# Output-projection scheduling: three output projections issued during the last window-attention units, with the residual add split from the projection step

A Trainium2 kernel in raw Bass, reviewed for correctness before it was run.

## The reference

~~~python
import jax, jax.numpy as jnp
from jax import lax
import numpy as np
D_MODEL = 1024
BATCH = 1
SEQ = 1024
DEPTH = 2
CHUNK = 64
N_META = 16
HEAD_DIM = 64
SB_HEADS = D_MODEL // 2 // HEAD_DIM
SWA_Q_HEADS = D_MODEL // 2 // HEAD_DIM
SWA_KV_HEADS = SWA_Q_HEADS // 4
SWA_GROUP = SWA_Q_HEADS // SWA_KV_HEADS
SWA_WINDOW = 128
WINDOW_CHUNKS = SWA_WINDOW // CHUNK
SB_BLOCK = 128
ROPE_THETA = 10000.0
NORM_EPS = 1e-6
SB_WIDTH = SB_HEADS * HEAD_DIM
SWA_Q_WIDTH = SWA_Q_HEADS * HEAD_DIM
SWA_KV_WIDTH = SWA_KV_HEADS * HEAD_DIM
D_MIX = SB_WIDTH + SWA_Q_WIDTH
D_IN = 4 * SB_WIDTH + 2 * SWA_Q_WIDTH + 2 * SWA_KV_WIDTH
kernel_name = "hybrid_stickbreak_swa_sink_meta"
def rmsnorm(x, g):
    xf = x.astype(jnp.float32)
    y = xf * lax.rsqrt(jnp.mean(xf * xf, axis=-1, keepdims=True) + NORM_EPS)
    return (y * g.astype(jnp.float32)).astype(x.dtype)
def rope(x, pos):
    half = HEAD_DIM // 2
    inv = jnp.power(ROPE_THETA, -jnp.arange(half, dtype=jnp.float32) / half)
    ang = pos.astype(jnp.float32)[:, None] * inv[None, :]
    cos = jnp.cos(ang)[None, :, None, :]
    sin = jnp.sin(ang)[None, :, None, :]
    xf = x.astype(jnp.float32)
    x1, x2 = xf[..., :half], xf[..., half:]
    return jnp.concatenate([x1 * cos - x2 * sin, x2 * cos + x1 * sin], axis=-1).astype(x.dtype)
def stick_breaking_attention(q, k, v):
    B, L = q.shape[0], q.shape[1]
    S = L - N_META
    scale = HEAD_DIM ** -0.5
    qf = q.astype(jnp.float32) * scale
    kf = k.astype(jnp.float32)
    vf = v.astype(jnp.float32)
    def block(q_start, nq):
        nk = q_start + nq
        z = jnp.einsum('bqhd,bkhd->bhqk', qf[:, q_start:nk], kf[:, :nk])
        t = q_start + jnp.arange(nq)
        s = jnp.arange(nk)
        causal = s[None, :] < t[:, None]
        log_beta = jax.nn.log_sigmoid(z)
        log_1m = jnp.where(causal, log_beta - z, 0.0)
        tail = lax.cumsum(log_1m, axis=3, reverse=True) - log_1m
        a = jnp.where(causal, jnp.exp(log_beta + tail), 0.0)
        return jnp.einsum('bhqk,bkhd->bqhd', a, vf[:, :nk])
    outs = [block(0, N_META)]
    outs += [block(N_META + i * SB_BLOCK, SB_BLOCK) for i in range(S // SB_BLOCK)]
    return jnp.concatenate(outs, axis=1).reshape(B, L, SB_WIDTH)
def _softmax_with_sink(logits, sink):
    sink_col = jnp.broadcast_to(sink, logits.shape[:-1] + (1,))
    return jax.nn.softmax(jnp.concatenate([logits, sink_col], axis=-1), axis=-1)[..., :-1]
def _band(xc):
    n = xc.shape[1]
    pad_tail = [(0, 0)] * (xc.ndim - 2)
    parts = [jnp.pad(xc, [(0, 0), (w, 0)] + pad_tail)[:, :n] for w in range(WINDOW_CHUNKS - 1, -1, -1)]
    return jnp.concatenate(parts, axis=2)
def sliding_window_gqa(q, k, v, sinks):
    B, L = q.shape[0], q.shape[1]
    S = L - N_META
    n = S // CHUNK
    scale = HEAD_DIM ** -0.5
    qf = q.astype(jnp.float32).reshape(B, L, SWA_KV_HEADS, SWA_GROUP, HEAD_DIM) * scale
    kf = k.astype(jnp.float32)
    vf = v.astype(jnp.float32)
    sink = sinks.astype(jnp.float32).reshape(SWA_KV_HEADS, SWA_GROUP)
    qm, qr = qf[:, :N_META], qf[:, N_META:]
    km, kr = kf[:, :N_META], kf[:, N_META:]
    vm, vr = vf[:, :N_META], vf[:, N_META:]
    s_mm = jnp.einsum('bqhgd,bkhd->bhgqk', qm, km)
    p_mm = _softmax_with_sink(s_mm, sink[None, :, :, None, None])
    o_m = jnp.einsum('bhgqk,bkhd->bqhgd', p_mm, vm)
    qc = qr.reshape(B, n, CHUNK, SWA_KV_HEADS, SWA_GROUP, HEAD_DIM)
    kb = _band(kr.reshape(B, n, CHUNK, SWA_KV_HEADS, HEAD_DIM))
    vb = _band(vr.reshape(B, n, CHUNK, SWA_KV_HEADS, HEAD_DIM))
    s_band = jnp.einsum('bnqhgd,bnkhd->bhgnqk', qc, kb)
    key_shift = WINDOW_CHUNKS - 1 - jnp.arange(WINDOW_CHUNKS * CHUNK) // CHUNK
    valid = jnp.arange(n)[:, None] >= key_shift[None, :]
    s_band = jnp.where(valid[:, None, :], s_band, -jnp.inf)
    s_meta = jnp.einsum('bnqhgd,bkhd->bhgnqk', qc, km)
    p = _softmax_with_sink(jnp.concatenate([s_meta, s_band], axis=-1),
                           sink[None, :, :, None, None, None])
    o_r = (jnp.einsum('bhgnqk,bkhd->bnqhgd', p[..., :N_META], vm)
           + jnp.einsum('bhgnqk,bnkhd->bnqhgd', p[..., N_META:], vb))
    o_r = o_r.reshape(B, S, SWA_KV_HEADS, SWA_GROUP, HEAD_DIM)
    return jnp.concatenate([o_m, o_r], axis=1).reshape(B, L, SWA_Q_WIDTH)
def hybrid_layer(h, pos, norm_g, w_in, w_out, sinks):
    B, L = h.shape[0], h.shape[1]
    u = rmsnorm(h, norm_g)
    proj = jnp.einsum('bld,de->ble', u, w_in)
    widths = [SB_WIDTH] * 4 + [SWA_Q_WIDTH, SWA_KV_WIDTH, SWA_KV_WIDTH, SWA_Q_WIDTH]
    splits = np.cumsum(widths)[:-1].tolist()
    sb_q, sb_k, sb_v, sb_g, sw_q, sw_k, sw_v, sw_g = jnp.split(proj, splits, axis=-1)
    sb_o = stick_breaking_attention(sb_q.reshape(B, L, SB_HEADS, HEAD_DIM),
                                    sb_k.reshape(B, L, SB_HEADS, HEAD_DIM),
                                    sb_v.reshape(B, L, SB_HEADS, HEAD_DIM))
    sb_o = sb_o * jax.nn.silu(sb_g.astype(jnp.float32))
    qr = rope(sw_q.reshape(B, L, SWA_Q_HEADS, HEAD_DIM), pos)
    kr = rope(sw_k.reshape(B, L, SWA_KV_HEADS, HEAD_DIM), pos)
    sw_o = sliding_window_gqa(qr, kr, sw_v.reshape(B, L, SWA_KV_HEADS, HEAD_DIM), sinks)
    sw_o = sw_o * jax.nn.silu(sw_g.astype(jnp.float32))
    mix = jnp.concatenate([sb_o, sw_o], axis=-1).astype(h.dtype)
    return h + jnp.einsum('ble,ed->bld', mix, w_out)
def setup_inputs(seed: int = 0) -> dict:
    key = jax.random.key(seed)
    ks = jax.random.split(key, 7)
    f32 = jnp.float32
    x = jax.random.normal(ks[0], (BATCH, SEQ, D_MODEL), f32)
    meta_tokens = jax.random.normal(ks[1], (N_META, D_MODEL), f32)
    norm_g = 1.0 + 0.02 * jax.random.normal(ks[2], (DEPTH, D_MODEL), f32)
    w_in = jax.random.normal(ks[3], (DEPTH, D_MODEL, D_IN), f32) * D_MODEL ** -0.5
    w_out = jax.random.normal(ks[4], (DEPTH, D_MIX, D_MODEL), f32) * D_MIX ** -0.5
    sinks = 0.5 * jax.random.normal(ks[5], (DEPTH, SWA_Q_HEADS), f32)
    final_norm_g = 1.0 + 0.02 * jax.random.normal(ks[6], (D_MODEL,), f32)
    return {"x": x, "meta_tokens": meta_tokens, "norm_g": norm_g, "w_in": w_in,
            "w_out": w_out, "sinks": sinks, "final_norm_g": final_norm_g}
def reference(x, meta_tokens, norm_g, w_in, w_out, sinks, final_norm_g):
    B = x.shape[0]
    meta = jnp.broadcast_to(meta_tokens.astype(x.dtype)[None], (B, N_META, D_MODEL))
    h = jnp.concatenate([meta, x], axis=1)
    pos = jnp.arange(h.shape[1], dtype=jnp.int32)
    for l in range(DEPTH):
        h = hybrid_layer(h, pos, norm_g[l], w_in[l], w_out[l], sinks[l])
    return rmsnorm(h, final_norm_g)[:, N_META:]
_drawn_inputs = setup_inputs
def setup_inputs(seed=0):
    import zlib
    import numpy as np
    out = dict(_drawn_inputs(seed))
    spreads = {}
    factors = {'norm_g': 4.528, 'sinks': 64.0, 'final_norm_g': 7.493}
    for name, (base, spread) in spreads.items():
        noise = np.random.default_rng([zlib.crc32(name.encode()), seed]).standard_normal(out[name].shape)
        drawn = base * np.exp(spread * noise) if base else spread * noise
        out[name] = __import__('jax').numpy.asarray(drawn.astype(out[name].dtype))
    for name, factor in factors.items():
        out[name] = (out[name] * factor).astype(out[name].dtype)
    return out
~~~

## The kernel before

This version passed the check below.

Parts that the change does not touch are left out, as marked.

~~~python
from contextlib import ExitStack
import numpy as np
import concourse.bass as bass
from concourse import mybir
F32 = mybir.dt.float32
F32R = mybir.dt.float32r
ACT = mybir.ActivationFunctionType
ALU = mybir.AluOpType
AX = mybir.AxisListType
DEPTH, D, SEQ, META = 2, 1024, 1024, 16
L = META + SEQ
HD = 64
PAIRS = 4
KT = D // 128
BLOCKS = 1 + SEQ // 128
DIN = 3328
SCALE = HD ** -0.5
EPS = 1e-6
CHUNKS = [(0, 400), (400, 384), (784, 256)]
IN_TILES = DIN // 128
TILES = IN_TILES + KT
Z_RING, T_RING, PT_RING, O_RING = 2, 2, 5, 2
P_RING, P_SLOT = 3, 688
REST_RING = 3
def q_start(b):
    return 0 if b == 0 else META + 128 * (b - 1)
def n_queries(b):
    return META if b == 0 else 128
def chunk_of(token):
    return max(c for c in range(3) if CHUNKS[c][0] <= token)
def key_segments(b):
    nk = META + 128 * b
    n = -(-nk // 512)
    step = -(-nk // (8 * n)) * 8
    cuts = list(range(0, nk, step)) + [nk]
    return [(cuts[i], cuts[i + 1]) for i in reversed(range(len(cuts) - 1))]
def tile_order():
    order = []
    for p in range(PAIRS):
        v, q, k, g = ("v", p, 1024 + 128 * p), ("q", p, 128 * p), ("k", p, 512 + 128 * p), ("g", p, 1536 + 128 * p)
        order += [v, g, q, k] if p == 0 else [v, q, k, g]
    order += [("sv", 0, 2688), ("sk", 0, 2560)]
    for kind, s in (("sq", 0), ("sq", 1), ("sg", 0), ("sg", 1), ("sq", 2), ("sq", 3), ("sg", 2), ("sg", 3)):
        order.append((kind, s, (2048 if kind == "sq" else 2816) + 64 * s))
    return order
ORDER = tile_order()
TILE_OF = {(kind, p): j for j, (kind, p, _) in enumerate(ORDER)}
WEIGHT = dict(Z=1.0, T=0.6, R=0.0, AV=0.6, AV_rest=0.15, SZ=0.7, SD=0.0, ST=0.4, SAV=1.0, gate=0.0, split=0.0)
OUT_ORDER = [4, 5, 6, 7, 2, 3, 0, 1]
META_UNIT = 8
UNITS = [(hp, r) for hp in range(2) for r in (0, META_UNIT, 1, 2, 3, 4, 5, 6, 7)]
HALF = len(UNITS) // 2
def unit_chunk(r):
    return 0 if r == META_UNIT else chunk_of(META + 128 * r)
def units_until(hp, c):
    return 1 + max(n for n, (h, r) in enumerate(UNITS) if h == hp and unit_chunk(r) == c)
def rope_tile(kind, s):
    return 0 if kind == "sk" else 1 + s
def layer_steps():
    def proj(kind, p):
        j = TILE_OF[kind, p]
        return [[("proj", j, c)] for c in range(2)] + [[("proj", j, 2)] + ([("split_w", j + 2)] if j + 2 < TILES else [])]
    def sb_unit(p):
        v, q, k, g = (proj(kind, p) for kind in "vqkg")
        v[2].append(("shift_v", p))
        q[0].append(("turn_v", p, 0))
        q[1] += [("turn_v", p, 1), ("turn_v", p, 2)]
        if p == 0:
            start = [("norm", 1, 0), ("high", 1, 0), ("low", 1, 0)] + v[0] + [("norm", 2, 0)] + g[0]
            start += [("high", 2, 0), ("low", 2, 0)]
            return [start, v[1] + g[1], v[2] + g[2]] + q + k
        return v + q + k + g
    def delayed(tasks):
        out = [list(task) for task in tasks] + [[], []]
        for i, task in enumerate(tasks):
            for step in task:
                if step[0] == "proj" and ORDER[step[1]][0] in ("sk", "sq"):
                    e = rope_tile(*ORDER[step[1]][:2])
                    out[i + 1].append(("rope_add", e, step[2]))
                    out[i + 2] += [("rope_high", e, step[2]), ("rope_low", e, step[2])]
        return out
    def swa_fill():
        tasks = proj("sv", 0) + proj("sk", 0) + proj("sq", 0) + proj("sq", 1)
        tasks[3] += [("turn_sv", 0), ("turn_sv", 1), ("turn_sv", 2)]
        tasks[4] += [("turn_sv", 3), ("turn_sv", 4)]
        for kind, s in (("sg", 0), ("sg", 1), ("sq", 2), ("sq", 3), ("sg", 2), ("sg", 3)):
            tasks += proj(kind, s)
        return delayed(tasks)
    def lagged(turn, value):
# ... lines 90 to 92 left out
    def sb_attention(p):
# ... lines 94 to 105 left out
            out.append(("R", p, b))
            for i, part in enumerate(values):
                out += ahead[-(-i * len(ahead) // len(values)):-(-(i + 1) * len(ahead) // len(values))] + part
        return [(WEIGHT[step[0]], step) for step in out]
    def swa_attention(first, last):
        out = []
        for n in range(first, last):
            out += [("ST", n, part) for part in (("main", "meta") if UNITS[n][1] != META_UNIT else ("meta",))]
            if n + 2 < len(UNITS):
                out.append(("SZ", n + 2))
            out += lagged([], [("SAV", n)])
            if n + 1 < len(UNITS):
                out.append(("SD", n + 1))
        return [(WEIGHT[step[0]], step) for step in out]
    def merge(weighted, fill, lead, pace=1.0):
        total, at, n, out = sum(w for w, _ in weighted), 0.0, 0, []
        for w, step in weighted:
            out.append(step)
            at += w
            while n < len(fill) and (n + lead) * total <= at * len(fill) * pace:
                out += fill[n]
                n += 1
        for rest in fill[n:]:
            out += rest
        return out
    waiting = []
    flat = lambda tasks: [step for task in tasks for step in task]
    steps = [("split_w", 0), ("split_w", 1)] + flat(sb_unit(0))
    window = swa_fill()
    for p in range(PAIRS):
        fill = sb_unit(p + 1) if p + 1 < PAIRS else window[:12]
        steps += merge(sb_attention(p), fill, 0.5)
    steps += [("SZ", 0)] + window[12] + lagged([], []) + window[13] + [("SZ", 1), ("SD", 0)] + flat(window[14:18])
    steps += merge(swa_attention(0, HALF), window[18:24], 0.3, 1.5)
    late = merge(swa_attention(HALF, len(UNITS)), window[24:], 0.5, 1.5) + lagged([], [])
    for n, (hp, r) in enumerate(UNITS):
        c = unit_chunk(r)
        if hp == 1 and n + 1 == units_until(1, c):
            at = max(late.index(("SAV", n)), late.index(("proj", TILE_OF["sg", 3], c))) + 1
            late[at:at] = [("gate", c), ("split", c, 2)]
    for c in range(3):
        at = late.index(("proj", TILE_OF["sg", 3], c)) + 1
        late[at:at] = [("split", c, 0), ("split", c, 1)]
    steps += late
    outs = [(i, c) for i in range(KT - 2) for c in range(3)] + [(i, c) for c in range(3) for i in (KT - 2, KT - 1)]
    waiting_sum = []
    for i, c in outs:
        j = IN_TILES + i
        steps += [("proj", j, c), ("square", i, c)]
        waiting_sum.append(("sum", i, c))
        keep = 0 if i == KT - 1 else 1
        while len(waiting_sum) > keep:
            step = waiting_sum.pop(0)
            steps += [step] if step[1] else []
        if c == 2 and j + 2 < TILES:
            steps.append(("split_w", j + 2))
        if (i, c) == (KT - 2, 1):
            steps += [("norm", 0, 1), ("high", 0, 1)]
        if (i, c) == (KT - 1, 1):
            steps.append(("low", 0, 1))
    return steps
STEPS = layer_steps()
def ring_uses():
    proj, z, turn, pt, av = {}, {}, {}, {}, {}
    np_, nz, nt, npt, nav = 0, 0, 0, 0, 0
    pt_left = {}
    proj_read, turn_read, pt_filled = [], [], []
    copies, v_parts = 0, 0
    h_at, sum_at = {}, {}
    for step in STEPS:
        kind = step[0]
        if kind == "proj":
            proj[step] = np_
            np_ += 1
            if step[1] >= IN_TILES:
                h_at[step[1] - IN_TILES, step[2]] = len(h_at) + 1
                proj_read.append(("h_ready", len(h_at)))
            else:
                tile, p, _ = ORDER[step[1]]
                e = p + PAIRS if tile == "sg" else p
                if tile in ("sk", "sq"):
                    name, e = "raw_in", rope_tile(tile, p)
# ... lines 188 to 198 left out
        elif kind in ("T", "ST", "turn_v", "turn_sv"):
# ... lines 200 to 208 left out
            if kind in ("T", "ST"):
                pt[step] = npt
                npt += 1
        elif kind in ("AV", "AV_rest", "SAV"):
            av[step] = nav
            if kind == "AV":
                for h in range(2):
                    pt_left[pt["T", step[1], step[2], h, step[3]]] = nav
            elif kind == "SAV":
                for part in ("main", "meta"):
                    if ("ST", step[1], part) in pt:
                        pt_left[pt["ST", step[1], part]] = nav
            nav += 1
    totals = dict(proj=np_, z=nz, turn=nt, pt=copies, av=nav)
    return proj, z, turn, pt, av, pt_left, proj_read, turn_read, pt_filled, h_at, sum_at, totals
(PROJ_AT, Z_AT, TURN_AT, PT_AT, AV_AT, PT_LEFT, PROJ_READ, TURN_READ, PT_FILLED, H_AT, SUM_AT,
 PER_LAYER) = ring_uses()
LAST_BLOCK = [max(b for b in range(BLOCKS) if q_start(b) < a + width) for a, width in CHUNKS]
LAST_TURN = {}
# ... lines 228 to 232 left out
SCANS = sum(len(key_segments(b)) for b in range(BLOCKS))
# ... lines 234 to 241 left out
SPLITS = [step for step in STEPS if step[0] == "split"]
def split_count(c, part, parts):
    at = SPLITS.index(("split", c, part))
    return sum(step[2] in parts for step in SPLITS[:at + 1])
def value_slot(c):
# ... lines 247 to 252 left out
OUT_BY_ACT = 4
OUT_COPIES = [(i + 1 + min(i + 1, OUT_BY_ACT), max(0, i + 1 - OUT_BY_ACT)) for i in range(BLOCKS - 1)]
V_META = 25
SPLIT_ROWS = [slice(0, 4), slice(4, 6), slice(6, 8)]
DVE_LINKS = 2 * 3 * (1 + PAIRS) + 5 * len(UNITS) - 2 + PAIRS * BLOCKS
def landed(j):
    return sum(16 * (3 if i >= IN_TILES else 2 if ORDER[i][0] in ("sq", "sg") else 1) for i in range(j % 2, j + 1, 2))
class Tally:
    def __init__(self, sem, per_layer, before=0):
        self.sem, self.per_layer, self.before = sem, per_layer, before
    def at(self, l, k):
        return l * self.per_layer + (self.before + k)
class Chain:
    def __init__(self, eng, sem, per_layer):
# ... lines 267 to 271 left out
def build(nc, x, meta, params, w_in, w_out, ident_d, rope_d, stick_d, out, h_spill):
    with ExitStack() as ctx:
        def sb(name, shape, dt=F32):
            return ctx.enter_context(nc.sbuf_tensor(name, shape, dt))
        def sem(name):
            return ctx.enter_context(nc.semaphore(name))
        def sb_at(name, shape, offset, dt=F32):
            return nc.alloc_sbuf_tensor_at(name, shape, dt, offset=offset)
        ROW = 4 * L
# ... lines 281 to 286 left out
        UH, UL = sb("UH", [128, KT, L], F32R), sb("UL", [128, KT, L], F32R)
        w_raw = sb("w_raw", [128, 2, KT, 128])
        WH, WL = sb("WH", [128, 2, KT, 128], F32R), sb("WL", [128, 2, KT, 128], F32R)
# ... lines 290 to 292 left out
        PT = sb("PT", [128, PT_RING, 512])
# ... lines 294 to 303 left out
        SQ = sb_at("SQ", [128, 4, 2 * L], x_base, F32R)
        SKH, SKL = sb_at("SKH", [128, 16, 80], kv_base, F32R), sb_at("SKL", [128, 16, 80], kv_base + 5120, F32R)
        kv_stage = sb_at("kv_stage", [128, 2, 1280], kv_base)
        P_early, P_late = sb_at("P_early", [128, 2 * L], mix_base + 6 * ROW), sb_at("P_late", [128, 2 * L], x_base)
        psum = ctx.enter_context(nc.psum_tensor("psum", [128, 8, 512], F32))
        banks = [psum[:, i, :] for i in range(8)]
        proj_bank, z_bank, t_bank, o_bank = banks[0:2], psum[:, 2:4, :], banks[4:6], banks[6:8]
        n = PER_LAYER
        ident_in, consts_in = sem("ident_in"), sem("consts_in")
# ... lines 313 to 321 left out
        wl_made = Tally(sem("wl_made"), TILES, 2)
        h_ready = Tally(sem("h_ready"), KT * 3, KT * 3)
        spilled = Tally(sem("spilled"), 16 * KT)
        h_back = [Tally(sem(f"h_back{t}"), 16) for t in range(KT)]
        proj_full = Tally(sem("proj_full"), n["proj"])
        squared, summed = Tally(sem("squared"), 3 * KT), Tally(sem("summed"), len(SUM_AT), len(SUM_AT))
        norm_full, rooted = Tally(sem("norm_full"), 3), Tally(sem("rooted"), 3)
# ... lines 329 to 352 left out
        dve_order = sem("dve_order")
        readers = dict(h_ready=h_ready, q_in=q_in, k_in=k_in, v_in=v_in,
                       g_in=g_in, sv_in=sv_in, raw_in=raw_in, v_turned=v_turned, pt_in=pt_in)
        def w_parts(l, j):
            raw = w_raw[:, j % 2, :, :]
            if j < IN_TILES:
                kind, _, c = ORDER[j]
                if kind in ("sq", "sg"):
# ... lines 361 to 363 left out
                return [(raw, w_in[l:l + 1, :, c:c + 128].rearrange("a (k p) n -> p (a k) n", p=128))]
            c = OUT_ORDER[j - IN_TILES] * 128
            w = w_out[l:l + 1, :, c:c + 128]
            return [(raw[:, 0:PAIRS, :], w[:, 0:512, :].rearrange("a (k p) n -> p (a k) n", p=128))] + [
# ... lines 368 to 395 left out
        def swapped_of(c):
            return vT[:, 1 + CHUNKS[c][0]:1 + CHUNKS[c][0] + CHUNKS[c][1]]
        def roped(c, e, low):
            first, count = 6 * c, CHUNKS[c][1] // 64
            meta_in = raw_of(0)[:, 0:META]
            tokens = raw_of(c)[:, CHUNKS[c][1] - 64 * count:CHUNKS[c][1]].rearrange("p (n t) -> p n t", t=64)
            if e:
                hp, j = divmod(e - 1, 2)
# ... lines 404 to 411 left out
        def chunk_uses(c):
            return slice(CHUNKS[c][0], CHUNKS[c][0] + CHUNKS[c][1])
        def squared_chunk(c):
            if c:
                return mix[:, :, chunk_uses(c)]
            return Vn[:, :, :].rearrange("p a d -> p (a d)")[:, 0:KT * CHUNKS[0][1]].rearrange("p (k n) -> p k n", k=KT)
        def staged_in(b):
            if b == 0:
# ... lines 420 to 428 left out
        def _(sp):
# ... lines 430 to 432 left out
            for l in range(DEPTH):
# ... lines 434 to 437 left out
                def spill(i):
                    sp.wait_ge(h_ready.sem, h_ready.at(l, H_AT[i, 2] - KT * 3))
                    t = OUT_ORDER[i]
                    sp.dma_start(h_spill[:, t, :], X[:, t, :]).then_inc(spilled.sem, 16)
# ... lines 442 to 459 left out
                for i, t in enumerate(OUT_ORDER):
# ... lines 461 to 464 left out
                    elif i == 6:
                        sp.wait_ge(turned.sem, turned.at(l, n["turn"]))
                    sp.dma_start(X[:, t, :], h_spill[:, t, :]).then_inc(h_back[t].sem, 16)
                for j in range(IN_TILES + 2, TILES):
                    load(j)
# ... lines 470 to 476 left out
        def _(pe):
# ... lines 478 to 499 left out
            for l in range(DEPTH):
                def proj_slot(use):
# ... lines 502 to 504 left out
                    else:
                        pe.wait_ge(h_ready.sem, h_ready.at(l, 0))
                    return proj_bank[use % 2]
                def turn_slot(use):
# ... lines 509 to 512 left out
                def project(step):
# ... lines 514 to 534 left out
                    if c == j == 0:
                        pe.wait_ge(wl_made.sem, wl_made.at(l, 1))
                        for k in range(KT):
                            ins = pe.matmul(bank[:, 0:width], WL[:, 0, k, :], UH[:, k, chunk_uses(0)],
                                            start=False, stop=(k == KT - 1))
                    ins.then_inc(proj_full.sem, 1)
                def turn_v(step):
                    _, p, part = step
# ... lines 543 to 563 left out
                def stick_scores(step):
# ... lines 565 to 570 left out
                    QK = stick_qk[p % 2]
# ... lines 572 to 633 left out
                def window_turn(step):
# ... lines 635 to 642 left out
                    else:
                        at = P_SLOT * (n_unit % P_RING) + 576
                        P = (P_late if UNITS[n_unit][0] else P_early)[0:rows, :]
# ... lines 646 to 708 left out
        def _(act):
# ... lines 710 to 722 left out
            for use in range(0, 2 * BLOCKS, 2):
# ... lines 724 to 732 left out
                if b in LAST_BLOCK:
                    c = LAST_BLOCK.index(b)
                    act.wait_ge(in_copied_a, b + 1)
                    act.wait_ge(in_copied_v, b + 1)
# ... lines 737 to 740 left out
            for l in range(DEPTH):
                def square(step):
                    _, i, c = step
                    if i == c == 0:
                        act.wait_ge(ml_made_g.sem, ml_made_g.at(l, 3))
                        act.wait_ge(ml_made_v.sem, ml_made_v.at(l, 6))
                        act.dma_start(par[:], params[l + 1:l + 2, :, :].rearrange("a p n -> p (a n)"))\
                            .then_inc(par_in.sem, 16)
                    act.wait_ge(h_ready.sem, h_ready.at(l, H_AT[i, c]))
                    t = OUT_ORDER[i]
                    act.activation(mix[:, t, chunk_uses(c)], X[:, t, chunk_uses(c)], ACT.Square).then_inc(squared.sem, 1)
                def project(step):
                    _, j, c = step
                    if j >= IN_TILES:
                        return
                    kind, p, _ = ORDER[j]
                    use, width = PROJ_AT[step], CHUNKS[c][1]
                    src = proj_bank[use % 2][:, 0:width]
                    act.wait_ge(proj_full.sem, proj_full.at(l, use + 1))
                    if kind == "v":
                        if c == 0 and p > 0:
                            act.wait_ge(v_shifted.sem, v_shifted.at(l, 2 * p))
                        ins = act.activation(vT[:, 1 + CHUNKS[c][0]:1 + CHUNKS[c][0] + width], src, ACT.Copy)
                        ins.then_inc(v_in.sem, 1)
                    elif kind == "q":
                        if j == 1:
                            act.wait_ge(spilled.sem, spilled.at(l, 16 * KT))
                        elif p >= 2:
                            act.wait_ge(z_full.sem, z_full.at(l, Z_AT["Z", p - 1, 0, 0]))
                        act.activation(stick_qk[p % 2][:, 0, chunk_uses(c)], src, ACT.Copy).then_inc(qh_made.sem, 1)
                    elif kind == "k":
                        if p == 0:
                            act.wait_ge(spilled.sem, spilled.at(l, 16 * KT))
                        elif p >= 2:
                            act.wait_ge(z_full.sem, z_full.at(l, Z_AT["Z", p - 1, 0, 0]))
                        act.activation(stick_qk[p % 2][:, 2, chunk_uses(c)], src, ACT.Copy).then_inc(kh_made.sem, 1)
                    elif kind == "g":
                        ins = act.activation(mix[:, p, chunk_uses(c)], src, ACT.Sigmoid)
                        ins.then_inc(g_act.sem, 1)
                        return
                    elif kind == "sg":
                        if c == 0:
                            act.wait_ge(z_full.sem, z_full.at(l, Z_AT["SZ", 0 if p < 2 else HALF] + 1))
                        gate = mix[:, PAIRS + p, chunk_uses(c)] if p < 2 else X[:, p, chunk_uses(c)]
                        ins = act.activation(gate, src, ACT.Tanh, scale=0.5)
                        ins.then_inc(g_act.sem, 1)
                        return
                    elif kind == "sv":
                        act.wait_ge(v_shifted.sem, v_shifted.at(l, 2 * PAIRS))
                        ins = act.activation(vT[:, 1 + CHUNKS[c][0]:1 + CHUNKS[c][0] + width], src, ACT.Copy, scale=0.5)
                        ins.then_inc(sv_in.sem, 1)
                    elif kind in ("sk", "sq"):
# ... lines 793 to 795 left out
                        else:
                            act.wait_ge(rope_low_made.sem, rope_low_made.at(l, 3 * (e - 1) + c + 1))
                        act.activation(raw_of(c), src, ACT.Copy).then_inc(raw_in.sem, 1)
                def rope_high(step):
                    _, e, c = step
# ... lines 801 to 876 left out
                def split(step):
                    _, c, part = step
                    act.wait_ge(proj_full.sem, proj_full.at(l, PROJ_AT["proj", IN_TILES - 1, c] + 1))
                    if part == 0:
                        act.wait_ge(o_done.sem, o_done.at(l, PAIRS * BLOCKS))
# ... lines 882 to 887 left out
                for step in STEPS:
# ... lines 889 to 891 left out
                    elif kind == "high":
                        high(l, step[1], step[2])
                    elif kind == "square":
                        square(step)
                    elif kind == "proj":
                        project(step)
                    elif kind == "turn_v":
# ... lines 899 to 926 left out
        def _(dve):
# ... lines 928 to 935 left out
            def norm(l, c, ahead):
                width = CHUNKS[c][1]
                if c == 0:
                    dve.wait_ge(par_in.sem, par_in.at(l, 16 + 16 * ahead))
# ... lines 940 to 943 left out
                k = 1 + 3 * c + refined.per_layer * ahead
                dve.scalar_tensor_tensor(out=t, in0=total, scalar=D * EPS, in1=r, op0=ALU.add, op1=ALU.mult)\
                    .then_inc(refined.sem, 1)
                dve.wait_ge(refined.sem, refined.at(l, k + 1))
                dve.scalar_tensor_tensor(out=t, in0=t, scalar=-0.5 * D ** 0.5, in1=r, op0=ALU.mult, op1=ALU.mult)\
                    .then_inc(refined.sem, 1)
                dve.wait_ge(refined.sem, refined.at(l, k + 2))
                dve.scalar_tensor_tensor(out=y, in0=t, scalar=1.5 * D ** 0.5, in1=r, op0=ALU.add, op1=ALU.mult)\
                    .then_inc(refined.sem, 1)
                dve.wait_ge(refined.sem, refined.at(l, k + 3))
# ... lines 954 to 962 left out
            def sum_input(c):
                dve.wait_ge(in_squared, c + 1)
                dve.tensor_reduce(dvT[:, chunk_uses(c)], squared_chunk(c).rearrange("p k n -> p n k"), AX.X, ALU.add)\
                    .then_inc(summed.sem, SUM_AT[KT - 1, c] - (SUM_AT[KT - 1, c - 1] if c else 0))
            for use in range(1, 2 * BLOCKS, 2):
# ... lines 968 to 972 left out
                    sum_input(0)
                if b == LAST_BLOCK[0] + 2:
                    dve.wait_ge(in_copied_a, LAST_BLOCK[0] + 1)
                    dve.wait_ge(in_copied_v, LAST_BLOCK[0] + 1)
                    norm(0, 0, 0)
                if b == LAST_BLOCK[0] + 3:
                    low(0, 0, 0)
            sum_input(1)
            dve.memset(Vn[:, 8:18:9, :], 0.0)
            dve.wait_ge(in_copied_a, BLOCKS)
            dve.wait_ge(in_copied_v, BLOCKS)
            dve.memset(small[0:1, 0, 0:1], 0.0).then_inc(h_ready.sem, KT * 3)
            sum_input(2)
            for l in range(DEPTH):
                chain = Chain(dve, dve_order, DVE_LINKS)
                chain.l = l
                link = chain.link
                def split_w(j):
                    dve.wait_ge(w_landed[j % 2].sem, w_landed[j % 2].at(l, landed(j)))
                    if j >= 2:
                        dve.wait_ge(proj_full.sem, proj_full.at(l, PROJ_AT["proj", j - 2, 2] + 1))
                    dve.wait_ge(wl_made.sem, wl_made.at(l, j - 1))
                    dve.tensor_copy(WH[:, j % 2, :, :], w_raw[:, j % 2, :, :]).then_inc(wh_made.sem, 1)
                def sum_squares(step):
                    _, i, c = step
                    dve.wait_ge(squared.sem, squared.at(l, H_AT[i, c]))
                    if i == 1:
                        before = mix[:, OUT_ORDER[0], chunk_uses(c)]
                    else:
                        before = dvT[:, chunk_uses(c)]
                        dve.wait_ge(summed.sem, summed.at(l, SUM_AT[i - 1, c]))
                    dve.tensor_tensor(dvT[:, chunk_uses(c)], before, mix[:, OUT_ORDER[i], chunk_uses(c)], ALU.add)\
                        .then_inc(summed.sem, 1)
                def project(step):
                    _, j, c = step
                    use, width = PROJ_AT[step], CHUNKS[c][1]
                    src = proj_bank[use % 2][:, 0:width]
                    if j >= IN_TILES:
                        t = OUT_ORDER[j - IN_TILES]
                        dve.wait_ge(proj_full.sem, proj_full.at(l, use + 1))
                        dve.wait_ge(h_back[t].sem, h_back[t].at(l, 16))
                        dve.tensor_tensor(X[:, t, chunk_uses(c)], src, X[:, t, chunk_uses(c)], ALU.add)\
                            .then_inc(h_ready.sem, 1)
                        return
                    kind, p, _ = ORDER[j]
                    if kind in ("q", "k"):
                        made, done, high = (qh_made, q_in, 0) if kind == "q" else (kh_made, k_in, 2)
                        dve.wait_ge(made.sem, made.at(l, 3 * p + c + 1))
                        QK = stick_qk[p % 2]
                        dve.tensor_tensor(QK[:, high + 1, chunk_uses(c)], src, QK[:, high, chunk_uses(c)].bitcast(F32),
                                          ALU.subtract).then_inc(done.sem, 1)
                    elif kind in ("g", "sg"):
                        dve.wait_ge(g_act.sem, g_act.at(l, 3 * (p if kind == "g" else PAIRS + p) + c + 1))
                        if kind == "g":
                            gate = mix[:, p, chunk_uses(c)]
                        else:
                            gate = mix[:, PAIRS + p, chunk_uses(c)] if p < 2 else X[:, p, chunk_uses(c)]
                        if kind == "g":
                            ins = dve.tensor_tensor(gate, src, gate, ALU.mult)
                        else:
                            ins = dve.scalar_tensor_tensor(out=gate, in0=gate, scalar=1.0, in1=src,
                                                           op0=ALU.add, op1=ALU.mult)
                        ins.then_inc(g_in.sem, 1)
                def shift_v(p):
                    dve.wait_ge(v_in.sem, v_in.at(l, 3 * p + 3))
                    if p:
                        dve.wait_ge(turned.sem, turned.at(l, TURN_AT["turn_v", p - 1, 2] + 1))
                    if p >= 2:
                        dve.wait_ge(o_done.sem, o_done.at(l, (p - 1) * BLOCKS))
                    dve.tensor_copy(v_end[:, p % 2, 1:BLOCKS], vT[:, tile_start(1):tile_start(BLOCKS - 1) + 1:128])\
                        .then_inc(v_shifted.sem, 1)
                    dve.tensor_tensor(dvT[:, :], vT[:, 0:L], vT[:, 1:L + 1], ALU.subtract).then_inc(v_shifted.sem, 1)
                def rope_add(step):
                    _, e, c = step
                    dve.wait_ge(raw_swapped[c].sem, raw_swapped[c].at(l, 64 * (e + 1)))
                    dve.wait_ge(raw_in.sem, raw_in.at(l, 3 * e + c + 1))
                    link(dve.tensor_tensor(swapped_of(c), swapped_of(c), sinT[:, chunk_uses(c)], ALU.mult))
                    link(dve.tensor_tensor(raw_of(c), raw_of(c), cosT[:, chunk_uses(c)], ALU.mult))
                    dve.tensor_tensor(raw_of(c), raw_of(c), swapped_of(c), ALU.add).then_inc(rope_added.sem, 1)
                def stick_scan(step):
                    _, p, b, i = step
# ... lines 1054 to 1056 left out
                    for h in range(2):
                        dve.wait_ge(z_read.sem, z_read.at(l, use + h + 1))
                        P = weights(p, b, h)
# ... lines 1060 to 1068 left out
                def stick_rest(step):
# ... lines 1070 to 1073 left out
                    slot = 4 + 2 * (g % 2)
                    square = rest_in[:, 1 if b else 0, :, :]
                    link(dve.tensor_scalar(square[0:count, :, 0:count], X[rows, slot:slot + 2, first:first + count],
                                           -1.0, None, ALU.add))
                    if g >= REST_RING:
                        before = divmod(g - REST_RING, BLOCKS)
                        dve.wait_ge(av_done.sem, av_done.at(l, AV_AT[("AV_rest",) + before] + 1))
                    dve.transpose(rest_T[0:32, g % REST_RING, :], square.rearrange("q h k -> q (h k)"))\
                        .then_inc(rest_turned.sem, 1)
                def stick_out(step):
# ... lines 1084 to 1091 left out
                    dve.scalar_tensor_tensor(out=gated, in0=o, scalar=v_end[:, p % 2, b:b + 1], in1=gated,
                                             op0=ALU.add, op1=ALU.mult).then_inc(o_done.sem, 1)
                def window_peak(step):
                    n_unit = step[1]
# ... lines 1096 to 1108 left out
                def window_weigh(step):
# ... lines 1110 to 1113 left out
                    dve.wait_ge(z_read.sem, z_read.at(l, Z_AT["SZ", n_unit] + 2))
                    link(dve.tensor_tensor(whole, sink, total, ALU.add))
                    link(dve.reciprocal(share, whole))
                    meta_part = window_weights(n_unit)[:, :, 0:META] if w == META else window_weights(n_unit)[:, :, 64:64 + META]
# ... lines 1118 to 1134 left out
                    else:
                        a = META + 128 * r
                        o = o_bank[g % O_RING][:, 0:256].rearrange("p (u j t) -> p j u t", u=2, j=2)
                        to = mix[:, rows, a:a + 128].rearrange("p j (u t) -> p j u t", u=2)
                    if hp:
                        dve.tensor_copy(to, o).then_inc(o_done.sem, 1)
                    else:
                        dve.tensor_tensor(to, o, to, ALU.mult).then_inc(o_done.sem, 1)
                def gate_window(c):
                    dve.wait_ge(g_in.sem, g_in.at(l, 3 * (PAIRS + 3) + c + 1))
                    dve.wait_ge(o_done.sem, o_done.at(l, PAIRS * BLOCKS + units_until(1, c)))
                    o = mix[:, 6:8, chunk_uses(c)]
                    dve.tensor_tensor(o, o, X[:, 2:4, chunk_uses(c)], ALU.mult).then_inc(gated.sem, 1)
                def split_low(step):
                    _, c, part = step
                    dve.wait_ge(mh_made.sem, mh_made.at(l, split_count(c, part, (0, 1, 2))))
                    rows = SPLIT_ROWS[part]
                    dve.tensor_tensor(UL[:, rows, chunk_uses(c)], mix[:, rows, chunk_uses(c)],
                                      UH[:, rows, chunk_uses(c)].bitcast(F32), ALU.subtract).then_inc(ml_made_v.sem, 1)
                for step in STEPS:
                    kind = step[0]
                    if kind == "split_w":
                        split_w(step[1])
                    elif kind == "norm":
                        norm(l, step[1], step[2])
                    elif kind == "low":
                        low(l, step[1], step[2])
                    elif kind == "sum":
                        sum_squares(step)
                    elif kind == "proj":
                        project(step)
                    elif kind == "shift_v":
                        shift_v(step[1])
                    elif kind == "rope_add":
                        rope_add(step)
                    elif kind == "Z":
                        stick_scan(step)
                    elif kind == "R":
                        stick_rest(step)
                    elif kind == "AV_rest":
                        stick_out(step)
                    elif kind == "SZ":
                        window_peak(step)
                    elif kind == "SD":
                        window_weigh(step)
                    elif kind == "SAV":
                        window_out(step)
                    elif kind == "gate":
                        gate_window(step[1])
                    elif kind == "split" and step[2]:
                        split_low(step)
                assert chain.k == DVE_LINKS, f"dve links {chain.k}"
            norm(DEPTH, 1, 0)
            norm(DEPTH, 2, 0)
            dve.wait_ge(u_scaled.sem, u_scaled.at(DEPTH, 3 * KT))
            for i in range(OUT_BY_ACT, BLOCKS - 1):
                dve.wait_ge(out_turned, 2 * i + 2)
                dve.tensor_copy(staged_out(i)[:, 512:1024], out_bank(i, 1)[:, :]).then_inc(out_ready_v, 1)
        @block.gpsimd
        def _(pool):
            pool.memset(small[:, 1, 0:1], 0.0).then_inc(wl_made.sem, 2)
            def low(l, c, ahead):
                pool.wait_ge(uh_made.sem, uh_made.at(l, 2 * c + 1 + 6 * ahead))
                pool.wait_ge(u_scaled.sem, u_scaled.at(l, KT * (c + 3 * ahead) + 4))
                pool.tensor_tensor(UL[:, 0:4, chunk_uses(c)], mix[:, 0:4, chunk_uses(c)],
                                   UH[:, 0:4, chunk_uses(c)].bitcast(F32), ALU.subtract).then_inc(ul_made_g.sem, 1)
            low(0, 0, 0)
# ... lines 1202 to 1222 left out
def kernel(x, meta_tokens, norm_g, w_in, w_out, sinks, final_norm_g):
# ... lines 1224 to 1228 left out
    rope_tables = np.stack([np.tile(np.cos(ang), (4, 1)), np.tile(np.concatenate([-np.sin(ang), np.sin(ang)]), (2, 1))]).astype(np.float32)
# ... lines 1230 to 1246 left out
    }
    arrays = {k: np.ascontiguousarray(a) for k, a in arrays.items()}
    nc = bacc.Bacc("TRN2", target_bir_lowering=False, num_devices=1)
    aps = [nc.dram_tensor("in_" + k, a.shape, F32, kind="ExternalInput").ap() for k, a in arrays.items()]
    out = nc.dram_tensor("out", (SEQ, D), F32, kind="ExternalOutput").ap()
    spill = nc.dram_tensor("h_spill", (128, KT, L), F32, kind="Internal").ap()
    build(nc, *aps, out, spill)
    r = run_bass_kernel_spmd(nc, [{"in_" + k: a for k, a in arrays.items()}], core_ids=[0])
    return r.results[0]["out"].reshape(1, SEQ, D)
~~~

## The change

The last window-attention units leave the tensor engine waiting on softmax, turns and gating, while chunks 0 and 1 of the mixed activations are already complete. The change issues three output projections, (0, 0), (1, 0) and (0, 1), just before the last three window value products, to fill those gaps. Their residual addition becomes a separate "add" step, kept after the attention so that the vector engine's attention work is not delayed. The first two output tiles are interleaved by chunk to keep projection, add, square and sum in one order, and the pace of the earlier window fill is relaxed slightly.

~~~diff
--- before.py
+++ after.py
@@ -46,8 +46,9 @@
 ORDER = tile_order()
 TILE_OF = {(kind, p): j for j, (kind, p, _) in enumerate(ORDER)}
 WEIGHT = dict(Z=1.0, T=0.6, R=0.0, AV=0.6, AV_rest=0.15, SZ=0.7, SD=0.0, ST=0.4, SAV=1.0, gate=0.0, split=0.0)
 OUT_ORDER = [4, 5, 6, 7, 2, 3, 0, 1]
+EARLY_OUTS = {(0, 0): ("SAV", 15), (1, 0): ("SAV", 16), (0, 1): ("SAV", 17)}
 META_UNIT = 8
 UNITS = [(hp, r) for hp in range(2) for r in (0, META_UNIT, 1, 2, 3, 4, 5, 6, 7)]
 HALF = len(UNITS) // 2
 def unit_chunk(r):
@@ -135,9 +136,9 @@
     for p in range(PAIRS):
         fill = sb_unit(p + 1) if p + 1 < PAIRS else window[:12]
         steps += merge(sb_attention(p), fill, 0.5)
     steps += [("SZ", 0)] + window[12] + lagged([], []) + window[13] + [("SZ", 1), ("SD", 0)] + flat(window[14:18])
-    steps += merge(swa_attention(0, HALF), window[18:24], 0.3, 1.5)
+    steps += merge(swa_attention(0, HALF), window[18:24], 0.3, 1.2)
     late = merge(swa_attention(HALF, len(UNITS)), window[24:], 0.5, 1.5) + lagged([], [])
     for n, (hp, r) in enumerate(UNITS):
         c = unit_chunk(r)
         if hp == 1 and n + 1 == units_until(1, c):
@@ -145,14 +146,17 @@
             late[at:at] = [("gate", c), ("split", c, 2)]
     for c in range(3):
         at = late.index(("proj", TILE_OF["sg", 3], c)) + 1
         late[at:at] = [("split", c, 0), ("split", c, 1)]
+    for (i, c), before in EARLY_OUTS.items():
+        late.insert(late.index(before), ("proj", IN_TILES + i, c))
     steps += late
-    outs = [(i, c) for i in range(KT - 2) for c in range(3)] + [(i, c) for c in range(3) for i in (KT - 2, KT - 1)]
+    first_outs = [(0, 0), (1, 0), (0, 1), (1, 1), (0, 2), (1, 2)]
+    outs = first_outs + [(i, c) for i in range(2, KT - 2) for c in range(3)] + [(i, c) for c in range(3) for i in (KT - 2, KT - 1)]
     waiting_sum = []
     for i, c in outs:
         j = IN_TILES + i
-        steps += [("proj", j, c), ("square", i, c)]
+        steps += ([("proj", j, c)] if (i, c) not in EARLY_OUTS else []) + [("add", i, c), ("square", i, c)]
         waiting_sum.append(("sum", i, c))
         keep = 0 if i == KT - 1 else 1
         while len(waiting_sum) > keep:
             step = waiting_sum.pop(0)
@@ -1002,19 +1006,21 @@
                         before = dvT[:, chunk_uses(c)]
                         dve.wait_ge(summed.sem, summed.at(l, SUM_AT[i - 1, c]))
                     dve.tensor_tensor(dvT[:, chunk_uses(c)], before, mix[:, OUT_ORDER[i], chunk_uses(c)], ALU.add)\
                         .then_inc(summed.sem, 1)
+                def add_out(step):
+                    _, i, c = step
+                    use, t = PROJ_AT["proj", IN_TILES + i, c], OUT_ORDER[i]
+                    dve.wait_ge(proj_full.sem, proj_full.at(l, use + 1))
+                    dve.wait_ge(h_back[t].sem, h_back[t].at(l, 16))
+                    dve.tensor_tensor(X[:, t, chunk_uses(c)], proj_bank[use % 2][:, 0:CHUNKS[c][1]], X[:, t, chunk_uses(c)],
+                                      ALU.add).then_inc(h_ready.sem, 1)
                 def project(step):
                     _, j, c = step
+                    if j >= IN_TILES:
+                        return
                     use, width = PROJ_AT[step], CHUNKS[c][1]
                     src = proj_bank[use % 2][:, 0:width]
-                    if j >= IN_TILES:
-                        t = OUT_ORDER[j - IN_TILES]
-                        dve.wait_ge(proj_full.sem, proj_full.at(l, use + 1))
-                        dve.wait_ge(h_back[t].sem, h_back[t].at(l, 16))
-                        dve.tensor_tensor(X[:, t, chunk_uses(c)], src, X[:, t, chunk_uses(c)], ALU.add)\
-                            .then_inc(h_ready.sem, 1)
-                        return
                     kind, p, _ = ORDER[j]
                     if kind in ("q", "k"):
                         made, done, high = (qh_made, q_in, 0) if kind == "q" else (kh_made, k_in, 2)
                         dve.wait_ge(made.sem, made.at(l, 3 * p + c + 1))
@@ -1164,8 +1170,10 @@
                     elif kind == "proj":
                         project(step)
                     elif kind == "shift_v":
                         shift_v(step[1])
+                    elif kind == "add":
+                        add_out(step)
                     elif kind == "rope_add":
                         rope_add(step)
                     elif kind == "Z":
                         stick_scan(step)
~~~

## The check

The check is the build for the chip, then a run in the instruction-level simulator with its race detector on. The run must end, and the outputs must be finite and agree with the reference within bounds. The ways it can end:

A. it passes
B. a data race: two accesses to the same memory (SBUF, PSUM or DRAM) that nothing orders, a PSUM bank conflict among them
C. a semaphore race: a wait that different increments can meet, or an increment or clear that is not ordered with a wait and can change what the wait sees
D. deadlock or hang: instructions wait on each other for ever, whether the build finds the cycle, the simulator stops, or the run times out
E. NaN or inf turns up in an output or on the way
F. wrong values: finite, but they differ from the reference by more than the check allows
G. a read of memory that was never written or still holds another tile's data, or an access out of bounds
H. the build refuses the kernel: no space, an operand or instruction that the hardware rules do not allow, or a check of the builder such as low-precision accumulation
I. the chip stops the program with an error

## The review, before the run

The riskiest place is the two-bank projection ring, because the change separates the write of a bank from its read.

**Projection banks.** `proj_bank` is `banks[0:2]`, and a use takes `proj_bank[use % 2]`. The PE writes the bank. For output tiles only DVE's `add_out` reads it, releasing it through `.then_inc(h_ready.sem, 1)`. `ring_uses` records this as `proj_read.append(("h_ready", len(h_at)))`. The body of `proj_slot` is partly hidden. It ends in an `else` for the first uses, and the earlier version passed the race detector, so it must wait for the reader of use − 2.

There are 26 input tiles of three chunks, so input uses are 0 to 77. The fill in `late` runs at pace 1.5, so the `sg` 3 tasks finish near the middle of `late`, before `("SAV", 15)`. The early uses are then:
- (0, 0) is use 78, bank 0, before SAV 15. It waits for the gate read of use 76, which is fine.
- (1, 0) is use 79, bank 1, before SAV 16. It waits for the gate read of use 77, which is fine.
- (0, 1) is use 80, bank 0, before SAV 17. It waits for the reader of use 78, which is `("h_ready", 1)`.

In layer 0 that target is 24 + 1 = 25. The initial memset has raised `h_ready` to 24, and only `("add", 0, 0)` supplies the next increment.

**Where that add stands.** All "add" steps are appended in the `outs` loop, after `steps += late`. DVE walks `STEPS` in order, so it must finish `window_out` for `("SAV", 17)` first. That step consumes `o_bank`, which the PE fills at SAV 17. `late.insert(late.index(before), ...)` places `("proj", 26, 1)` directly before that SAV in the PE's stream.

The circle is: PE at (0, 1) waits for `h_ready` 25; DVE reaches that add only after `window_out(17)`; `window_out(17)` waits for the PE's SAV 17; SAV 17 stands behind (0, 1). Moving the fill does not help. Three output results need two banks, and none is drained before SAV 17. A missing slot wait would be an overwrite race, but the ring is built to wait.

**Checked and found sound:**
- Counting order: early projections followed by the rest give (0,0), (1,0), (0,1), (1,1), (0,2), (1,2). `first_outs` has the same order, so `H_AT`, the adds, the `squared` counts and `SUM_AT` agree.
- Inputs of early projections: chunk 0 ends at unit 12 and chunk 1 at unit 15. Their gate and split steps precede SAV 15 and SAV 17 respectively. (0, c) still precedes (1, c), so a wait made once at the first output tile of each chunk still covers both.
- Weights: `split_w` 26 and 27 follow the last chunks of tiles 24 and 25. `split_w` 28 and 29 still follow the last chunk of tiles 26 and 27, which are the last uses of their slots.
- `mix` reuse: `square` at (0, 0) still waits for `ml_made_g` 3 and `ml_made_v` 6, and stays after `late`.
- `spill` of the next layer waits on `H_AT[i, 2]`, which is still the last of the three chunks of tile i.
- Pace 1.2: the last of the six fill tasks enters at about 5.3/7.2 = 0.74 of the weight. SZ 9 begins near 0.80, so the chunk-0 rope of `sq` 3 is issued before the scores need it.
- `add_out` keeps the old operands, waits and increment. It makes no link, so the `DVE_LINKS` assertion holds.
- Numerics do not change: the same products and adds in the same order per element.

The place that deserves the least trust is the third `EARLY_OUTS` entry, `(0, 1): ("SAV", 17)`, against a ring of two banks drained only after `late`.

Chances: A 4%, B 2%, C 1%, D 90%, E 0.5%, F 1%, G 0.5%, H 1%, I 0%.

Forecast: D

## The result

The version deadlocked.

~~~text
DeadlockException: Deadlock detected!
simulate(): machine quiescent with 7 timeline(s) still parked — deadlock:
  core 0 I-11383: parked on SemWait { wait: SyncWait { sync_type: semaphore, id: 170, ant_name: Some("gated"), wait_mode: sem_ge_imm, wait_value: Some(3), wait_reg: None }, receive_overhead_ns: 8 }
  core 0 I-11385: parked on DeviceAcquire { device: Engine { engine: Activation, component: WAIT_STAGE }, role: OTHER, parts: DeviceParts { mask: 65535, mode: 0 } }
  core 0 I-14007: parked on SemWait { wait: SyncWait { sync_type: semaphore, id: 169, ant_name: Some("av_done"), wait_mode: sem_ge_imm, wait_value: Some(102), wait_reg: None }, receive_overhead_ns: 7 }
  core 0 I-14009: parked on DeviceAcquire { device: Engine { engine: DVE, component: WAIT_STAGE }, role: OTHER, parts: DeviceParts { mask: 65535, mode: 0 } }
  core 0 I-15824: parked on SemWait { wait: SyncWait { sync_type: semaphore, id: 123, ant_name: Some("wh_made"), wait_mode: sem_ge_imm, wait_value: Some(29), wait_reg: None }, receive_overhead_ns: 8 }
  core 0 I-241: parked on SemWait { wait: SyncWait { sync_type: semaphore, id: 170, ant_name: Some("gated"), wait_mode: sem_ge_imm, wait_value: Some(3), wait_reg: None }, receive_overhead_ns: 0 }
  core 0 I-4782: parked on SemWait { wait: SyncWait { sync_type: semaphore, id: 125, ant_name: Some("h_ready"), wait_mode: sem_ge_imm, wait_value: Some(25), wait_reg: None }, receive_overhead_ns: 12 }
  Core 0: DVE waits for PE, PE waits for DVE.
  Core 0: DVE is stuck at I-14007 (TensorCopy, kernel.py:1146): av_done (Sem169) is 101 and must be >= 102. PE I-4813 (Matmult, kernel.py:670) would add 1, but comes 30 instructions after I-4782, where PE is stuck; 102 more instructions would add to it.
  Core 0: PE is stuck at I-4782 (EventSemaphore, just before kernel.py:532): h_ready (Sem125) is 24 and must be >= 25. DVE I-14015 (TensorTensor, kernel.py:1015) would add 1, but comes 5 instructions after I-14007, where DVE is stuck; 47 more instructions would add to it.
  Core 0: PL is stuck at I-15824 (EventSemaphore, just before kernel.py:1229): wh_made (Sem123) is 28 and must be >= 29. DVE I-14035 (TensorCopy, kernel.py:999) would add 1, but comes 17 instructions after I-14007, where DVE is stuck; 39 more instructions would add to it.
  Core 0: SP is stuck at I-241 (DMACopy, kernel.py:471): gated (Sem170) is 2 and must be >= 3. DVE I-14010 (TensorTensor, kernel.py:1153) would add 1, but comes 2 instructions after I-14007, where DVE is stuck; 3 more instructions would add to it.
[cut]
~~~

## The repair

A later version passed the same check. Against the failing version:

~~~diff
--- before.py
+++ after.py
@@ -41,19 +41,19 @@
         order += [v, g, q, k] if p == 0 else [v, q, k, g]
     order += [("sv", 0, 2688), ("sk", 0, 2560)]
     for kind, s in (("sq", 0), ("sq", 1), ("sg", 0), ("sg", 1), ("sq", 2), ("sq", 3), ("sg", 2), ("sg", 3)):
         order.append((kind, s, (2048 if kind == "sq" else 2816) + 64 * s))
     return order
 ORDER = tile_order()
 TILE_OF = {(kind, p): j for j, (kind, p, _) in enumerate(ORDER)}
 WEIGHT = dict(Z=1.0, T=0.6, R=0.0, AV=0.6, AV_rest=0.15, SZ=0.7, SD=0.0, ST=0.4, SAV=1.0, gate=0.0, split=0.0)
 OUT_ORDER = [4, 5, 6, 7, 2, 3, 0, 1]
-EARLY_OUTS = {(0, 0): ("SAV", 15), (1, 0): ("SAV", 16), (0, 1): ("SAV", 17)}
+EARLY_OUTS = {(0, 0): ("SAV", 14), (1, 0): ("SAV", 16)}
 META_UNIT = 8
 UNITS = [(hp, r) for hp in range(2) for r in (0, META_UNIT, 1, 2, 3, 4, 5, 6, 7)]
 HALF = len(UNITS) // 2
 def unit_chunk(r):
     return 0 if r == META_UNIT else chunk_of(META + 128 * r)
 def units_until(hp, c):
     return 1 + max(n for n, (h, r) in enumerate(UNITS) if h == hp and unit_chunk(r) == c)
 def rope_tile(kind, s):
     return 0 if kind == "sk" else 1 + s
~~~

## Why

The third early projection needs a PSUM bank that is freed only after the step it was placed in front of.

**The ring.** Projections use two banks, through `proj_bank[use % 2]`. A use may start only when the reader of the use two before it has finished. For output tiles that reader is recorded by `proj_read.append(("h_ready", len(h_at)))`. In this version only `add_out` raises `h_ready` after the initial memset, through `.then_inc(h_ready.sem, 1)`.

Each layer has 26 input tiles of three chunks, so input uses are 0 to 77. The fill ends well before the early steps, so they become:
- (0, 0), use 78, bank 0, which waits for the reader of use 76;
- (1, 0), use 79, bank 1, which waits for the reader of use 77;
- (0, 1), use 80, bank 0, which waits for the add of (0, 0).

The two waits on input tiles can be met during the attention. The third is on `h_ready`. The memset with `.then_inc(h_ready.sem, KT * 3)` sets it to 24, so in layer 0 the target is 25. The message shows this: `h_ready (Sem125) is 24 and must be >= 25`.

**Code order.** On PE, `late.insert(late.index(before), ...)` with `(0, 1): ("SAV", 17)` puts the projection directly before SAV 17. The waiter is therefore ahead of the SAV 17 matmuls. On DVE, `window_out` for unit 17 comes first, then the gate and split of chunk 2, then `("add", 0, 0)`. All adds are appended after `steps += late`.

So PE stops at (0, 1) until DVE has done the add of (0, 0). DVE stops in `window_out` until PE has finished SAV 17. Neither can move.

The tool names both halves. DVE is at a `TensorCopy`, with `av_done (Sem169) is 101 and must be >= 102`. The PE matmul that would raise it `comes 30 instructions after I-4782, where PE is stuck`. The DVE instruction at kernel.py:1015, which by the diff's line count is the `tensor_tensor` in `add_out`, comes five after the one where DVE is stuck.

The totals agree. For `av_done`, 101 + 1 + 102 = 204, which is 102 for each of two layers. The awaited count is thus the last value product of layer 0, which is SAV 17. For `h_ready`, 24 + 1 + 47 = 72, which is the initial 24 and 24 for each layer.

The pool, SP and activation waits on `wh_made` and `gated` are consequences. The pool and SP waits need DVE instructions behind the stuck copy, and activation waits for the same third `gated` as SP.

**The repair.** Dropping `(0, 1): ("SAV", 17)` from `EARLY_OUTS` removes the circle. Two early results fit the two banks, and for its bank each waits only for the reader of an input tile. The projection of (0, 1) is then issued by the `outs` loop, after SAV 17 in PE's stream. It still waits for the add of (0, 0), but DVE can reach that add. The order itself is corrected, and no wait is weakened, so this is a cure.

Moving (0, 0) from SAV 15 to SAV 14 has nothing to do with the fault. Chunk 0 is complete after unit 12 and its gate and split steps stand before SAV 14, so the move is only a matter of schedule. Removing the third entry alone, with (0, 0) left at SAV 15, was not run.

Part of the body of `proj_slot` is left out above, the slot wait included. The tool's wait on `h_ready` shows its effect here, but not its text.

## On a chip

Yes, a chip would hang: both waits are real semaphore waits in the two engines' own instruction streams, and each increment stands behind the other engine's wait. This rests on the code and on the Trainium skill's page "Debugging Trainium Hangs", which lists an unsatisfiable set of semaphore waits as a cause of hangs; no chip run is shown.

## The review in hindsight

The review was right. What decided it was numbering the early projections as uses 78, 79 and 80 of a two-bank ring, and then asking who reads use 78 and where that reader stands in DVE's order. That gave `h_ready` 25 against an initial 24, and the circle through `window_out` of unit 17, which the tool printed with the same numbers.

The review inferred the slot wait from `PROJ_READ` and from the earlier version passing under the race detector, because that part of the body of `proj_slot` was not printed. It kept the alternative, an overwrite race, at a small chance. No real flaw shows.

## What to carry to other kernels

When a producer step is moved earlier and its consumer stays where it was, count how many results are outstanding at the worst point and compare that with the number of ring slots. If the count exceeds the slots, find the instruction that frees the slot and list what stands before it in its engine's order. If the producer step waits for that slot, and that list contains a wait that can be met only by an instruction behind that step in the producer's order, the two engines deadlock however the rest is timed.
